# A change to a kernel

A Trainium2 kernel in raw Bass. Each change is traced through the code before it is run; then its result is given, and at the end why.

## The inputs

From the reference program:

~~~python
D_MODEL = 1024
BATCH = 1
SEQ = 512
DEPTH = 2
HEAD_DIM = 64
EPS = 1e-6
N_BRANCH = 3
CONV_WIDTH = D_MODEL
CONV_KERNEL = 31
RET_HEADS = 4
RET_QK_DIM = D_MODEL // RET_HEADS
RET_V_DIM = 2 * RET_QK_DIM
RET_CHUNK = 128
RET_THETA = 10000.0
ATTN_HEADS = D_MODEL // HEAD_DIM
ATTN_KV_HEADS = 4
ATTN_WINDOW = 128
ATTN_BLOCK = 128
ROPE_THETA = 500000.0
ROPE_DIM = HEAD_DIM // 4
IN_SPLITS = (
    2 * CONV_WIDTH,
    CONV_WIDTH,
    RET_HEADS * RET_QK_DIM,
    RET_HEADS * RET_QK_DIM,
    RET_HEADS * RET_V_DIM,
    RET_HEADS * RET_V_DIM,
    ATTN_HEADS * HEAD_DIM,
    ATTN_KV_HEADS * HEAD_DIM,
    ATTN_KV_HEADS * HEAD_DIM,
    ATTN_HEADS * HEAD_DIM,
    N_BRANCH * D_MODEL,
)
IN_WIDTH = sum(IN_SPLITS)
DEPTH_2 = 1
CHUNK = 64
GM_BLOCK = 128
GM_GROUP_DIM = 128
GM_WIDTH = D_MODEL
GM_GROUPS = GM_WIDTH // GM_GROUP_DIM
HG_DK = 128
HG_DV = 128
HG_HEADS = D_MODEL // 128
HG_KWIDTH = HG_HEADS * HG_DK
HG_WIDTH = HG_HEADS * HG_DV
HG_CHUNK = 16
def setup_inputs(seed=0):
    out = dict(first_inputs(seed))
    for name, value in second_inputs(seed + 1).items():
        if name != "x":
            out[name + "_2"] = value
    return out
def setup_inputs(seed=0):
    import zlib
    import numpy as np
    out = dict(_drawn_inputs(seed))
    spreads = {}
    factors = {'conv_b': 3.066,
     'conv_ln_g': 5.144,
     'conv_ln_b': 5.909,
     'q_norm_g': 8.0,
     'k_norm_g': 8.0,
     'attn_sink': 8.0}
    for name, (base, spread) in spreads.items():
        noise = np.random.default_rng([zlib.crc32(name.encode()), seed]).standard_normal(out[name].shape)
        drawn = base * np.exp(spread * noise) if base else spread * noise
        out[name] = __import__('jax').numpy.asarray(drawn.astype(out[name].dtype))
    for name, factor in factors.items():
        out[name] = (out[name] * factor).astype(out[name].dtype)
    return out
~~~

## The kernel

This version passes the check below. Parts that the changes do not touch are left out, as marked.

~~~python
import concourse.bass as bass
from concourse import mybir
from contextlib import ExitStack
P = 128
T = 512
PRIMED = 1
D = 1024
NT = D // P
DEPTH = 2
TAPS = 31
PAD = TAPS // 2
PARTNER = [r + 8 if r < 8 else r - 8 if r < 16 else r for r in range(32)]
# ... lines 13 to 18 stand in the diff
CHUNK16 = 16
SEGMENTS = (16, 32, 64, 128)
FF = 2816
FF_GROUPS = (8, 8, 6)
ALPHA = 2.0 ** 0.25
# ... lines 24 to 29 left out
BLOCK_G = DEPTH * LAYER_GROUPS
BLOCK_U = DEPTH * LAYER_USES
HG, GM_V, HG_OUT, GM_U, GM_OUT, MIX_OUT, PLE = (0, 8, 10, 14, 16, 20, 22)
N_SLABS = 4 * BLOCK_G + 4 * 22 + 2 + 8 + 2 * 22 + 8 * 3
C_NORM, C_CB, C_CG, C_CLB = 0, 8, 16, 24
C_DW = 32
C_BG = C_DW + 8 * TAPS
C_QG, C_KG = C_BG + 24, C_BG + 25
# ... lines 38 to 40 left out
B_LN0, B_IN, B_GM, B_LB, B_OG, B_LN1, B_LN2, B_PLE = 0, 16, 80, 96, 112, 120, 136, 152
NVEC2 = 160
U_SIZE = 14208
U_A, U_B, U_C, U_VT, U_SG, U_T, U_VF, U_DT = 0, 2048, 4096, 6144, 8192, 10240, 12288, 13312
def build(nc, ins, out, xsave):
    f32, f32r, i16, i32 = mybir.dt.float32, mybir.dt.float32r, mybir.dt.int16, mybir.dt.int32
    A = mybir.ActivationFunctionType
    O = mybir.AluOpType
    AX = mybir.AxisListType.X
    ctx = ExitStack()
    with ctx:
        def sb(name, shape, dt=f32):
            return ctx.enter_context(nc.sbuf_tensor(name, shape, dt))
# ... lines 54 to 56 left out
        hhi = sb("hhi", [P, NT, T], f32r)
        hlo = sb("hlo", [P, NT, T], f32r)
        zhi = sb("zhi", [P, NT, T], f32r)
        zlo = sb("zlo", [P, NT, T], f32r)
        cv = sb("cv", [P, NT, VW])
        yr = sb("yr", [P, NT, T])
# ... lines 63 to 65 left out
        ones = sb("ones", [P, P])
        blk64 = sb("blk64", [P, P])
        vec = sb("vec", [P, NVEC])
        vec2 = sb("vec2", [P, NVEC2])
# ... lines 70 to 72 left out
        U = sb("U", [P, U_SIZE])
        gem = ctx.enter_context(nc.psum_tensor("gem", [P, 4, T], f32))
        xp = ctx.enter_context(nc.psum_tensor("xp", [P, 4, T], f32))
        H = ((hhi, hlo), (zhi, zlo), (zhi, zlo))
        Z = ((zhi, zlo), (hhi, hlo), (hhi, hlo))
        def tiles(off, n, w=T):
# ... lines 79 to 86 left out
        QK, OT, ST, SG, TT, VF = (tiles(U_A, 4), tiles(U_B, 4), tiles(U_C, 4), tiles(U_SG, 4),
                                  tiles(U_T, 4), tiles(U_VF, 2))
        VT = tiles(U_VT, 4)
        DT = U[:, U_DT:U_DT + 896]
        RS = U[:, U_DT:U_DT + T]
        ROOT = xp[:, 3, :]
        KA = tiles(U_A, 2)
        VTA = tiles(U_VT, 4, 256)
        QR = [U[:, a:a + T] for a in (U_A + 2 * T, U_A + 3 * T, U_C, U_C + T,
                                      U_B, U_B + T, U_B + 2 * T, U_B + 3 * T)]
        NORMED = [KA[:, 0, :], KA[:, 1, :]] + QR
        RT = [U[:, a:a + T] for a in (U_C + 2 * T, U_SG + 2 * T, U_SG + 3 * T)]
        PB = [[U[:, U_T:U_T + T], U[:, U_T + T:U_T + 2 * T]],
              [U[:, U_T + 8 * P:U_T + 11 * P], U[:, U_T + 11 * P:U_T + 14 * P]],
              [U[:, U_T + 14 * P:U_T + 17 * P], U[:, U_T + 17 * P:U_T + 20 * P]]]
        PT = [[U[:, a + n * T:a + (n + 1) * T] for n in (2, 3)] for a in (U_C, U_SG)]
# ... lines 103 to 108 stand in the diff
        KT, VTK = tiles(11 * T, 4, P), tiles(12 * T, 4, P)
        KES, QDS = (dict(zip(SEGMENTS, [first] + [U[:, n * T:(n + 1) * T] for n in rest]))
                    for first, rest in ((KE, (14, 16, 18)), (QD, (15, 17, 19))))
        SS = tiles(20 * T, 3, P)
        at, DEC, KF, QF = 21 * T, {}, {}, {}
        for w in SEGMENTS:
            DEC[w], KF[w], QF[w] = (U[:, a:a + T // w] for a in range(at, at + 3 * T // w, T // w))
            at += 3 * T // w
        OH, OSQ, HT = (U[:, n * T:(n + 1) * T] for n in (22, 23, 24))
        VG = XC = tiles(0, 8)
        MG2 = PL = tiles(U_C, 8)
# ... lines 120 to 122 left out
        VNT = tiles(U_VF, 2)
        GW2 = tiles(U_SG + 1024, 2)
        NEGLG, NSK, DW = sm[:, 0:8], sm[:, 8:24], sm[:, 24:56]
        EPS, EPS5, ONE = sm[:, 56:57], sm[:, 57:58], sm[:, 58:59]
        MX, DEN = sm[:, 59:63], sm[:, 63:67]
        NM, SX, RSUM, ES = ([sm[:, c:c + 4], sm[:, c + 4:c + 8]] for c in (67, 75, 83, 91))
# ... lines 129 to 131 left out
        def sem(name):
            return ctx.enter_context(nc.semaphore(name))
        raw_in = [sem(f"raw_in{i}") for i in range(2)]
        hi_done, lo_done, slab_done = sem("hi_done"), sem("lo_done"), sem("slab_done")
        evac = [sem(f"evac{b}") for b in range(4)]
        const_in, x_in, x_out, tab_in, vec_in = (sem(n) for n in ("const_in", "x_in", "x_out", "tab_in", "vec_in"))
        x_first = [sem(f"x_first{i}") for i in range(4)]
# ... lines 139 to 146 stand in the diff
        layer_done, out_ready = sem("layer_done"), sem("out_ready")
        lg_ready, dt_arg, dt_ready, roped = sem("lg_ready"), sem("dt_arg"), sem("dt_ready"), sem("roped")
        v_done, v_sums, v_ready, score_done, st_ready = (sem(n) for n in (
            "v_done", "v_sums", "v_ready", "score_done", "st_ready"))
        vt_done, vt_ready = sem("vt_done"), sem("vt_ready")
        pv_done, o_ready, conv_done = sem("pv_done"), sem("o_ready"), sem("conv_done")
        osq, ossq, ovar, orstd = (sem(n) for n in ("osq", "ossq", "ovar", "orstd"))
        a_sq, a_ssq, a_rs, a_kn, a_rope = (sem(n) for n in ("a_sq", "a_ssq", "a_rs", "a_kn", "a_rope"))
        s_done, m_ready, p_exp, r_ready, p_ready0, p_ready1 = (sem(n) for n in (
            "s_done", "m_ready", "p_exp", "r_ready", "p_ready0", "p_ready1"))
        t_done, t_ready, ao_done, ao_read, th_ready = (sem(n) for n in (
            "t_done", "t_ready", "ao_done", "ao_read", "th_ready"))
        csum, cmean, cssq, cvar, crstd, cn, cs = (sem(n) for n in (
            "csum", "cmean", "cssq", "cvar", "crstd", "cn", "cs"))
        lb_arg, lb_exp, lb_ready = (sem(n) for n in ("lb_arg", "lb_exp", "lb_ready"))
        f_ready, lf_ready, scan_done, gap_ready, eb_ready, gap_exp, ke_ready, qd_ready = (sem(n) for n in (
            "f_ready", "lf_ready", "scan_done", "gap_ready", "eb_ready", "gap_exp", "ke_ready", "qd_ready"))
        klev_ready, lev_ready = sem("klev_ready"), sem("lev_ready")
        hg_t, hg_tr, hg_sc, hg_sel, hg_p, hg_up, hg_inter = (sem(n) for n in (
            "hg_t", "hg_tr", "hg_sc", "hg_sel", "hg_p", "hg_up", "hg_inter"))
        hg_osq, hg_var, hg_rstd = sem("hg_osq"), sem("hg_var"), sem("hg_rstd")
        vn_ready, vn_t, vnt_ready, gm_done, gm_read = (sem(n) for n in (
            "vn_ready", "vn_t", "vnt_ready", "gm_done", "gm_read"))
        sg_used = sem("sg_used")
# ... lines 171 to 174 left out
        def _(sp):
            W = ins["slabs"]
            sp.dma_start(raw[:, 0, :], W[0]).then_inc(raw_in[0], 16)
            for i in range(4):
                sp.dma_start(XN[:, 2 * i:2 * i + 2, :], ins["x"][:, 2 * i:2 * i + 2, :]).then_inc(x_first[i], 16)
            sp.dma_start(raw[:, 1, :], W[1]).then_inc(raw_in[1], 16)
            with sp.Fori(1, N_SLABS // 2) as g:
# ... lines 182 to 189 stand in the diff
        @block.gpsimd
        def _(pool):
            pool.memset(ones[:, :], 1.0).then_inc(consts, 1)
            pool.memset(EPS, RMS_EPS).then_inc(consts, 1)
            pool.memset(EPS5, LN_EPS).then_inc(consts, 1)
            pool.memset(ONE, 1.0).then_inc(consts, 1)
            pool.memset(cv[:, :, 0:PAD], 0.0).then_inc(consts, 1)
            pool.memset(cv[:, :, PAD + T:VW], 0.0).then_inc(consts, 1)
# ... lines 198 to 221 left out
            for L in range(DEPTH):
# ... lines 223 to 225 left out
                if L:
                    pool.wait_ge(z_ready, L * 40 + PRIMED)
                for h in range(2):
                    pool.memset(yr[:, 4 * h:4 * h + 4, :], 0.0).then_inc(yr_clear, 1)
                    low((clear + h) // 4, (clear + h) % 4)
                lows(clear + 2, first)
                for p in range(9):
                    if p:
                        probabilities(L, 3 * p - 1)
                    if p < 8:
                        low((first + p) // 4, (first + p) % 4)
# ... lines 237 to 242 stand in the diff
            pe.wait_ge(consts, 1)
            (hhi, hlo), (zhi, zlo) = H[DEPTH], Z[DEPTH]
            def gemm(G, k, outs, first=None):
                pe.wait_ge(lo_done, G * 4 + (k + 1))
                for bank, uses, terms in outs:
                    pe.wait_ge(evac[bank], uses + PRIMED)
                    for n, (r, hi, lo) in enumerate(terms):
                        if first is not None:
                            pe.wait_ge(first[0], first[1] + (n + 1))
                        wh = whi[:, k % 4, r * P:(r + 1) * P]
                        wl = wlo[:, k % 4, r * P:(r + 1) * P]
# ... lines 254 to 256 left out
                        mm = pe.matmul(o, wl, hi, start=False, stop=(n == len(terms) - 1))
                mm.then_inc(slab_done, 1)
            def forms(n):
# ... lines 260 to 266 left out
                def abreast(G, ks, uses, first, k0=0):
                    for r in range(NT):
                        pe.wait_ge(h_ready, first + (r + 1))
                        for k in ks:
# ... lines 271 to 273 left out
                            wh, wl = (w[:, k % 4, r * P:(r + 1) * P] for w in (whi, wlo))
# ... lines 275 to 277 left out
                            mm = pe.matmul(o, wl, hhi[:, r, :], start=False, stop=(r == NT - 1))
                            if r == NT - 1:
                                mm.then_inc(slab_done, 1)
                def half(G, k, uses, first=None):
                    gemm(G, k, [((2 * k + j) % 4, uses + (2 * k + j) // 4,
                                 [(4 * j + r, zhi[:, r, :], zlo[:, r, :]) for r in range(4)]) for j in range(2)], first)
                return hslab, zslab, abreast, half
            def square_sum(n, bank):
                pe.wait_ge(sq_sum, n + 1)
                pe.matmul(xp[:, bank, :], ones[:, :], TT[:, 2, :], start=True, stop=False)
                pe.wait_ge(sq_ready, 8 * n + 8)
                pe.matmul(xp[:, bank, :], ones[:, :], TT[:, 1, :], start=False, stop=True).then_inc(ssq, 1)
            def mean_sum(n):
                pe.wait_ge(ln_part, n + 1)
                pe.matmul(xp[:, 0, :], ones[:, :], TT[:, 3, :], start=True, stop=True).then_inc(ln_mean, 1)
# ... lines 293 to 301 stand in the diff
                hslab, zslab, abreast, half = forms(L)
                def plain_rows(i, a, b, arriving=False):
                    k = i % 4
                    for r in range(a, b):
                        if arriving:
                            pe.wait_ge(h_ready, L * 16 + (r + 1))
# ... lines 308 to 310 left out
                        wh, wl = (w[:, k, r * P:(r + 1) * P] for w in (whi, wlo))
                        pe.matmul(gem[:, k, :], wh, zhi[:, r, :], start=(r == 0), stop=False)
                        pe.matmul(gem[:, k, :], wh, zlo[:, r, :], start=False, stop=False)
                        mm = pe.matmul(gem[:, k, :], wl, zhi[:, r, :], start=False, stop=(r == NT - 1))
                        if r == NT - 1:
                            mm.then_inc(slab_done, 1)
# ... lines 317 to 338 left out
                def values(G, u):
                    for s in range(4):
                        pe.wait_ge(lo_done, G * 4 + (4 + s + 1))
                        for tb in range(4):
# ... lines 343 to 345 left out
                            for kt in range(2):
                                wh, wl = (w[:, s, kt * T:(kt + 1) * T] for w in (whi, wlo))
# ... lines 348 to 350 left out
                                mm = pe.matmul(o, hlo[:, k, c], wh, start=False, stop=(k == NT - 1))
# ... lines 352 to 354 left out
                def scores(hd, j):
# ... lines 356 to 360 left out
                    for r in range(2):
                        mm = pe.matmul(xp[:, 2 + j % 2, :], QK[:, 2 + r, j * P:(j + 1) * P], QK[:, r, :],
                                       start=(r == 0), stop=(r == 1))
                    mm.then_inc(score_done, 1)
                def pv(hd, v):
# ... lines 366 to 370 left out
                    for j in range(4):
                        mm = pe.matmul(xp[:, v % 2, :], VT[:, j, v * P:(v + 1) * P], ST[:, j, :],
# ... lines 373 to 417 left out
                for v in range(2):
                    pe.wait_ge(evac[2 + v], u + 2 + PRIMED)
                    for tb in range(4):
                        mm = pe.transpose(xp[:, 2 + v, tb * P:(tb + 1) * P],
# ... lines 422 to 431 left out
                def rows(k, a, b):
                    bank, use = (k, u) if k < 4 else (3, u + (k - 3))
                    for r in range(a, b):
# ... lines 435 to 437 left out
                        wh, wl = (w[:, k % 4, r * P:(r + 1) * P] for w in (whi, wlo))
# ... lines 439 to 441 left out
                        mm = pe.matmul(o, wl, hhi[:, r, :], start=False, stop=(r == NT - 1))
                        if r == NT - 1:
                            mm.then_inc(slab_done, 1)
                def qk(t):
# ... lines 446 to 456 left out
                    for n, cols in spans(c):
                        lo, hi = max(n - 1, 0), min(n + 2, 4)
                        for hf in range(2):
                            rows = slice(hf * 64, hf * 64 + 64)
                            mm = pe.matmul(scores_of(t, hf)[:, cols], QR[p][rows, n * P:(n + 1) * P],
# ... lines 462 to 566 left out
            def head_products(p, G, u, cuts):
                def rows(a, b):
                    for n in range(a, b):
# ... lines 570 to 573 left out
                        wh, wl = (w[:, k, r * P:(r + 1) * P] for w in (whi, wlo))
                        pe.matmul(gem[:, k, :], wh, hhi[:, r, :], start=(r == 0), stop=False)
                        pe.matmul(gem[:, k, :], wh, hlo[:, r, :], start=False, stop=False)
                        mm = pe.matmul(gem[:, k, :], wl, hhi[:, r, :], start=False, stop=(r == NT - 1))
                        if r == NT - 1:
                            mm.then_inc(slab_done, 1)
                def score(bank, keys, queries):
                    for tb in range(4):
                        c = slice(tb * P, (tb + 1) * P)
                        mm = pe.matmul(xp[:, bank, c], keys[:, c], queries[:, c], start=True, stop=True)
# ... lines 584 to 587 left out
                for n, src in enumerate((KES[P], VFH)):
                    for tb in range(4):
                        mm = pe.transpose(xp[:, n, tb * P:(tb + 1) * P], src[:, tb * P:(tb + 1) * P], ident[:, :])
# ... lines 591 to 603 left out
                for tb in range(3):
                    mm = pe.matmul(xp[:, 2, tb * P:(tb + 1) * P], KT[:, tb, :], VTK[:, tb, :], start=True, stop=True)
# ... lines 606 to 611 left out
                for tb in range(1, 4):
                    c = slice(tb * P, (tb + 1) * P)
                    mm = pe.matmul(xp[:, 3, c], SS[:, tb - 1, :], QDS[P][:, c], start=False, stop=(tb == 3),
# ... lines 615 to 640 left out
            def spatial(i):
# ... lines 642 to 644 left out
                for tb in range(4):
                    mm = pe.matmul(xp[:, 2 + i % 2, tb * P:(tb + 1) * P], VNT[:, i % 2, tb * P:(tb + 1) * P],
                                   GW[:, i, :], start=True, stop=True)
                mm.then_inc(gm_done, 1)
            for i in range(NT):
                hslab(BLOCK_G + GM_U, i, BLOCK_U + GM_U)
                pe.wait_ge(vn_ready, i + 1)
                for tb in range(4):
                    mm = pe.transpose(xp[:, i % 2, tb * P:(tb + 1) * P], VG[:, i, tb * P:(tb + 1) * P], ident[:, :])
                mm.then_inc(vn_t, 1)
                if i:
                    spatial(i - 1)
# ... lines 657 to 663 stand in the diff
                if i == 4:
                    mean_sum(2)
            Gp, up = BLOCK_G + PLE, BLOCK_U + PLE
            for k in range(2):
                pe.wait_ge(lo_done, Gp * 4 + (k + 1))
                pe.wait_ge(h_ready, 16 * DEPTH + 10)
                for j in range(4):
                    pe.wait_ge(evac[j], up + k + PRIMED)
# ... lines 672 to 680 stand in the diff
                        shifted_sums(2, XC[:, 7, :])
            abreast(Gp, range(2, 5), up + 2, 16 * DEPTH + 10, k0=2)
            for k in range(5, 10):
                hslab(Gp, k, up + 2, k0=2)
            m0, z0 = 0, Z0 + 24
            for n in FF_GROUPS:
                with pe.Fori(0, n // 2) as it:
                    for k in range(2, 6):
                        hslab(Gp + (it + (2 + m0 // 4)), k, up + (it + (4 + m0 // 4)), k0=2)
# ... lines 690 to 698 left out
        def _(act):
# ... lines 700 to 715 left out
            def read(k, dst, func, bias=0.0, scale=1.0, bank=None):
                b = k % 4 if bank is None else bank
                act.activation(dst, gem[:, b, :], func, bias=bias, scale=scale).then_inc(evac[b], 1)
            def log_exp():
                act.preload_act_table_set("natural_log_exp_and_others")
            def inv_sqrt(dst, src, n, eps, count):
                act.activation(dst, src, A.Ln, bias=eps, scale=1.0 / n)
                act.drain()
                act.activation(dst, dst, A.Exp, scale=-0.5).then_inc(count, 1)
            def square(n, i, src):
                if i >= 3:
                    act.wait_ge(sq_added, 5 * n + (i - 2))
                act.activation(TT[:, i % 2 if i else 2, :], src, A.Square).then_inc(sq_ready, 1)
            def norm_root(n, eps):
                act.wait_ge(ssq, n + 1)
                inv_sqrt(RS, xp[:, 0 if n < DEPTH else 2, :], D, eps, rstd)
# ... lines 732 to 746 stand in the diff
            log_exp()
            high(0, 0, False)
            for i in range(NT):
                if i % 2 == 0:
                    act.wait_ge(x_first[i // 2], 16)
                square(0, i, XN[:, i, :])
# ... lines 753 to 758 left out
            def layer(L):
# ... lines 760 to 762 left out
                act.wait_ge(ssq, L + 1)
# ... lines 764 to 907 left out
                def exps(t):
# ... lines 909 to 911 left out
                    for hf in range(2):
                        for b, (n, cols) in enumerate(spans(c)):
                            x = hf * k + b
                            act.activation(PB[c][hf][:, cols], scores_of(t, hf)[:, cols], A.Exp, bias=NM[i][:, x:x + 1],
                                           scale=0.125, accum_out=RSUM[i][:, x:x + 1])
# ... lines 917 to 964 left out
                def merged(use):
# ... lines 966 to 976 left out
                with act.Fori(0, 2) as it:
                    for k in range(4):
# ... lines 979 to 983 left out
                        act.activation(TT[:, 2 + k % 2, :], TT[:, k % 2, :], A.Silu,
                                       bias=vec[:, bass.ds(i + C_CLB, 1)], scale=vec[:, bass.ds(i + C_CG, 1)])\
# ... lines 986 to 1003 left out
                for i in range(NT):
# ... lines 1005 to 1011 left out
                    else:
                        for j in LN_TURNS[i]:
                            centered(0, j, XN[:, j, :])
                if L < DEPTH - 1:
                    act.wait_ge(layer_done, L + 1 + PRIMED)
                    act.dma_start(xsave[L + 1], XN).then_inc(x_out, 16)
            for L in range(DEPTH):
                layer(L)
            def col(c, i):
# ... lines 1021 to 1027 stand in the diff
            act.activation(LBT, LBT, A.Exp).then_inc(lb_exp, 1)
            f_n = B_IN + 24
            def el_f(G, hd, first=False):
                act.preload_act_table(A.Sigmoid)
# ... lines 1032 to 1041 left out
                act.activation(BC, F1, A.Ln).then_inc(lf_ready, 1)
# ... lines 1043 to 1124 left out
            for i in range(NT):
# ... lines 1126 to 1128 left out
                act.activation(VNT[:, i % 2, :], xp[:, i % 2, :], A.Copy).then_inc(vnt_ready, 1)
# ... lines 1130 to 1135 left out
            act.wait_ge(z_ready, DEPTH * 40 + 16 + PRIMED)
            act.dma_start(GW2, ins["p"]).then_inc(p_in, 16)
            log_exp()
            for i in range(NT):
                high(BLOCK_G + MIX_OUT + i // 4, i % 4 + 3)
                for j in LN_TURNS[i]:
                    centered(2, j, XC[:, j, :])
            Gp, up = BLOCK_G + PLE, BLOCK_U + PLE
            act.wait_ge(z_ready, DEPTH * 40 + 24 + PRIMED)
            high(Gp, 3)
            shifted_root(2)
            act.wait_ge(slab_done, Gp * 4 + 1 + PRIMED)
# ... lines 1148 to 1163 stand in the diff
                act.wait_ge(sg_used, max(k - 2 - 3, 0) + PRIMED)
                read(k, SGB[:, k % 4, :], A.Sigmoid, bias=col(B_PLE, k - 2))
            m0 = 0
            act.preload_act_table(A.Silu)
            for g, n in enumerate(FF_GROUPS):
                with act.Fori(0, n // 2) as it:
                    for k in range(2, 6):
                        Gf = Gp + (it + (2 + m0 // 4))
                        tick(Gf, k)
                        if k % 2 == 0:
                            act.wait_ge(z_ready, it * 2 + (DEPTH * 40 + 24 + sum(FF_GROUPS[:g])) + PRIMED)
# ... lines 1175 to 1177 left out
                if g < 2:
                    with act.Fori(0, 2) as it:
                        for k in range(2, 6):
                            high(Gp + (it + (2 + m0 // 4)), k + 3)
                else:
                    log_exp()
                    for i in range(NT):
                        if i < 5:
                            high(Gp + (2 + m0 // 4), i + 5)
                        for j in LN_TURNS[i]:
# ... lines 1188 to 1195 stand in the diff
            dve.sem_inc(z_ready, 1)
            dve.sem_inc(ke_ready, 1)
            dve.sem_inc(qd_ready, 1)
            dve.sem_inc(sg_used, 1)
            dve.sem_inc(layer_done, 1)
            dve.wait_ge(consts, 6)
            (hhi, hlo), (zhi, zlo) = H[DEPTH], Z[DEPTH]
            def split(hi, lo, src, count):
# ... lines 1204 to 1269 stand in the diff
                dve.wait_ge(p_hi, L * 8 + i + 1)
                stt(lo, XN[:, i, :], g, hi.bitcast(f32), O.mult, O.subtract).then_inc(h_ready, 1)
            dve.wait_ge(vec_in, 16)
# ... lines 1273 to 1278 left out
            def layer(L):
                g0, u0 = L * LAYER_GROUPS, L * LAYER_USES
                (hhi, hlo), (zhi, zlo) = H[L], Z[L]
                def product(G, k):
                    dve.wait_ge(slab_done, G * 4 + (k + 1) + PRIMED)
                def normed(tiles):
                    def rest(i):
                        dve.wait_ge(n_hi, L * 8 + i + 1)
                        tt(hlo[:, i, :], xp[:, 1 + i % 2, :], hhi[:, i, :].bitcast(f32), O.subtract).then_inc(h_ready, 1)
# ... lines 1288 to 1294 left out
                def scale(slabs):
# ... lines 1296 to 1595 left out
                with dve.Fori(0, 4) as it:
                    for k in (1, 3):
# ... lines 1598 to 1600 left out
                        tt(TT[:, k // 2, :], gem[:, k, :], SG[:, k // 2, :], O.mult).then_inc(evac[k], 1)
# ... lines 1602 to 1604 left out
                with dve.Fori(0, 2) as it:
                    for k in range(4):
                        i = it * 4 + k
                        dve.wait_ge(evac[k], u0 + (it + RET_GATE[1] + 1) + PRIMED)
                        tt(TT[:, k % 2, :], yr[:, i, :], SG[:, k, :], O.mult)
                        dve.drain()
                        tt(TT[:, k % 2, :], MG[:, i, :], TT[:, k % 2, :], O.add)
                        dve.drain()
                        split(zhi[:, i, :], zlo[:, i, :], TT[:, k % 2, :], z_ready)
                        dve.drain()
# ... lines 1615 to 1632 stand in the diff
                return vec2[:, c + i:c + i + 1] if isinstance(i, int) else vec2[:, bass.ds(i + c, 1)]
            def product(G, k):
                dve.wait_ge(slab_done, G * 4 + (k + 1) + PRIMED)
            l0, l1 = vec2[:, B_LB:B_LB + 8], vec2[:, B_LB + 8:B_LB + 16]
            tt(LB, l0, l1, O.max)
            dve.drain()
# ... lines 1639 to 1648 stand in the diff
            dve.reciprocal(OML, OML)
            dve.drain()
            tt(LB, LBT[:, 0:8], OML, O.mult)
            dve.drain()
            ts(OML, LB, -1.0, 1.0, O.mult, O.add).then_inc(lb_ready, 1)
            dve.wait_ge(tab_in, DEPTH * 32 + 16)
            dve.memset(U[:, 21 * T:22 * T], 1.0)
# ... lines 1656 to 1788 left out
            for i in range(NT):
# ... lines 1790 to 1794 left out
                tt(TT[:, 1, :], TT[:, 0, :], cv[:, i, 0:T], O.mult)
                dve.drain()
                split(zhi[:, i, :], zlo[:, i, :], TT[:, 1, :], z_ready)
                dve.drain()
            with dve.Fori(0, 3) as it:
                merge(BLOCK_G + (it + GM_OUT), BLOCK_U + (it + GM_OUT), lambda r: it * 2 + r, False)
# ... lines 1801 to 1825 stand in the diff
                tt(TT[:, k % 2, :], SGB[:, k % 4, :], PL[:, i, :], O.mult).then_inc(sg_used, 1)
                dve.drain()
                stt(cv[:, i, 0:T], yr[:, i, :], ALPHA, TT[:, k % 2, :], O.mult, O.add)
                dve.drain()
            m0, z0 = 0, 0
            for n in FF_GROUPS:
                with dve.Fori(0, n // 2) as it:
                    G, u = Gp + (it + (2 + m0 // 4)), up + (it + (4 + m0 // 4))
                    for k in (3, 5):
                        product(G, k)
                        dve.wait_ge(evac[(k - 1) % 4], u + 1 + PRIMED)
                        j = (k - 3) // 2
                        tt(TT[:, j, :], gem[:, k % 4, :], SGB[:, j, :], O.mult).then_inc(evac[k % 4], 1)
                        dve.drain()
                        split(zhi[:, it * 2 + j, :], zlo[:, it * 2 + j, :], TT[:, j, :], z_ready)
                        dve.drain()
                m0 += 2 * n
                def added(i):
# ... lines 1844 to 1858 stand in the diff
def kernel(**inputs):
    import numpy as np
    import concourse.bacc as bacc
# ... lines 1862 to 1950 left out
    vec2 = np.concatenate([cols(a[n]) for n in (
# ... lines 1952 to 1994 left out
~~~

## The check

Each version is built for the chip and then run in the instruction-level simulator with its race detector on. The run must end, and the outputs must be finite and agree with the reference within bounds. A version can fail by a data race, a semaphore race, a deadlock, NaN or inf, wrong values, a read of memory that it has not written, or a refusal by the build. The simulator fills memory that was never written with NaN and refuses most reads of bytes that still belong to an earlier tile.

## Change 1, to the kernel above

~~~diff
--- before.py
+++ after.py
@@ -13,6 +13,7 @@
 EARLY, EARLY_GLU, EARLY_PIECE = 4, 8, 12
 HEAD_CUT = 27
 PLAIN = 4
+LAST_ORDER = (0, 1, 2, 3, 7, 6, 5, 4)
 LN_TURNS = ((), (), (), (), (), (0, 1, 2, 3), (4,), (5, 6, 7))
 VW = T + 2 * PAD
 HEADS = 4
@@ -103,6 +104,7 @@
         TH = U[:, U_VT + 2 * T:U_VT + 3 * T]
         ZT = [U[:, U_VT + 3 * T:U_VT + 4 * T], U[:, U_VF + T:U_VF + 2 * T]]
         MG, XN = tiles(U_A, 8), tiles(U_C, 8)
+        DS = U[:, U_T:U_T + T]
         DSQ, VAR = U[:, U_VF:U_VF + T], U[:, U_VF + T:U_VF + 2 * T]
         F1, F2, BC, EB, ENB, E3, QS, KD = (U[:, n * T:(n + 1) * T] for n in range(8))
         KE, QD, VFH, SMK = (U[:, n * T:(n + 1) * T] for n in (8, 9, 10, 13))
@@ -139,8 +141,9 @@
         gm_in, gb_in, p_in, out_done = (sem(n) for n in ("gm_in", "gb_in", "p_in", "out_done"))
         consts, passed = sem("consts"), sem("passed")
         sq_ready, sq_added, sq_sum, ssq, rstd = (sem(n) for n in ("sq_ready", "sq_added", "sq_sum", "ssq", "rstd"))
-        ln_part, ln_mean, ln_cent, ln_rest, ln_off, ln_dsq, ln_var, ln_mul, ln_out = (sem(n) for n in (
-            "ln_part", "ln_mean", "ln_cent", "ln_rest", "ln_off", "ln_dsq", "ln_var", "ln_mul", "ln_out"))
+        ln_part, ln_mean, ln_cent, ln_rest, ln_off, ln_dsq, ln_var, ln_mul, ln_hi, ln_out = (sem(n) for n in (
+            "ln_part", "ln_mean", "ln_cent", "ln_rest", "ln_off", "ln_dsq", "ln_var", "ln_mul", "ln_hi", "ln_out"))
+        ds_ready, far_ready = sem("ds_ready"), sem("far_ready")
         h_ready, z_ready = sem("h_ready"), sem("z_ready")
         rs_ready, scaled, yr_clear = sem("rs_ready"), sem("scaled"), sem("yr_clear")
         p_hi, n_made, n_hi = sem("p_hi"), sem("n_made"), sem("n_hi")
@@ -182,8 +185,8 @@
                 for s in range(2):
                     sp.wait_ge(lo_done, g * 2 + (s - 1))
                     sp.dma_start(raw[:, s, :], W[g * 2 + s]).then_inc(raw_in[s], 16)
-            for i in range(NT):
-                sp.wait_ge(out_ready, i + 1)
+            for n, i in enumerate(LAST_ORDER):
+                sp.wait_ge(out_ready, n + 1)
                 sp.dma_start(out[i], yr[:, i, :]).then_inc(out_done, 16)
             sp.wait_ge(out_done, 16 * NT)
             sp.wait_ge(x_out, 16 * (DEPTH - 1))
@@ -237,6 +240,9 @@
                         probabilities(L, 3 * p + 1)
                 at = first + 8
             lows(at, N_SLABS)
+            pool.wait_ge(ds_ready, 1)
+            for i in LAST_ORDER[4:]:
+                pool.tensor_tensor(cv[:, i, 0:T], cv[:, i, 0:T], DS, O.add).then_inc(far_ready, 1)
         @block.tensor
         def _(pe):
             pe.sem_inc(slab_done, 1)
@@ -293,9 +299,12 @@
             def shifted_sums(n, last):
                 pe.wait_ge(ln_rest, (0, None, 1, 2)[n] + 1)
                 pe.matmul(xp[:, 1, :], ones[:, :], TT[:, 3, :], start=True, stop=False)
+                pe.wait_ge(sq_sum, DEPTH + n + 1)
+                pe.matmul(xp[:, 2, :], ones[:, :], TT[:, 2, :], start=True, stop=False)
                 pe.wait_ge(ln_cent, 8 * n + 8)
                 pe.matmul(xp[:, 1, :], ones[:, :], last, start=False, stop=True).then_inc(ln_off, 1)
-                square_sum(DEPTH + n, 2)
+                pe.wait_ge(sq_ready, 8 * (DEPTH + n) + 8)
+                pe.matmul(xp[:, 2, :], ones[:, :], TT[:, 1, :], start=False, stop=True).then_inc(ssq, 1)
             def layer(L):
                 g0, u0 = L * LAYER_GROUPS, L * LAYER_USES
                 (hhi, hlo), (zhi, zlo) = H[L], Z[L]
@@ -657,7 +666,7 @@
             spatial(7)
             with pe.Fori(0, 4) as it:
                 branch_out(BLOCK_G + (it + GM_OUT), BLOCK_U + (it + GM_OUT), (z_ready, Z0 + 8 + PRIMED))
-            merged = [(r, (hhi if r < 6 else zhi)[:, r, :], (hlo if r < 6 else zlo)[:, r, :]) for r in range(NT)]
+            merged = [(r, hhi[:, r, :], hlo[:, r, :]) for r in range(NT)]
             for i in range(NT):
                 gemm(BLOCK_G + MIX_OUT + i // 4, i % 4, [(i % 4, BLOCK_U + MIX_OUT + i // 4, merged)],
                      (z_ready, Z0 + 16 + PRIMED) if i == 0 else None)
@@ -672,9 +681,9 @@
                     for r in range(2):
                         wh, wl = (w[:, k, (2 * j + r) * P:(2 * j + r + 1) * P] for w in (whi, wlo))
                         o = gem[:, j, :]
-                        pe.matmul(o, wh, hhi[:, 6 + r, :], start=(r == 0), stop=False)
-                        pe.matmul(o, wh, hlo[:, 6 + r, :], start=False, stop=False)
-                        mm = pe.matmul(o, wl, hhi[:, 6 + r, :], start=False, stop=(r == 1))
+                        pe.matmul(o, wh, zhi[:, r, :], start=(r == 0), stop=False)
+                        pe.matmul(o, wh, zlo[:, r, :], start=False, stop=False)
+                        mm = pe.matmul(o, wl, zhi[:, r, :], start=False, stop=(r == 1))
                     if j == 3:
                         mm.then_inc(slab_done, 1)
                     if k == 0 and j == 1:
@@ -732,15 +741,22 @@
             def shifted_root(n):
                 act.wait_ge(ln_off, (0, None, 1, 2)[n] + 1)
                 act.activation(DSQ, xp[:, 1, :], A.Square, scale=1.0 / D).then_inc(ln_dsq, 1)
+                if n == 3:
+                    act.activation(DS, xp[:, 1, :], A.Copy, scale=-1.0 / D).then_inc(ds_ready, 1)
                 act.wait_ge(ln_var, (0, None, 1, 2)[n] + 1)
-                inv_sqrt(RS, VAR, 1.0, EPS5, rstd)
+                act.activation(RS, VAR, A.Ln, bias=EPS5)
+                act.drain()
+                act.activation(ROOT, RS, A.Exp, scale=-0.5).then_inc(rstd, 1)
             def centered(n, i, src):
                 act.wait_ge(ln_cent, 8 * n + i + 1)
                 square(DEPTH + n, i, src)
-            def affine(n, i, src, gcol, count=None):
-                act.wait_ge(ln_mul, (0, None, 8, 16)[n] + i + 1)
-                act.activation(yr[:, i, :], src, A.Identity, bias=vec2[:, gcol + NT + i:gcol + NT + i + 1],
-                               scale=vec2[:, gcol + i:gcol + i + 1]).then_inc(ln_out if count is None else count, 1)
+            def ln_high(n, i, src, gcol):
+                act.wait_ge(ln_mul, (0, None, 8)[n] + i + 1)
+                act.activation(H[DEPTH][0][:, i, :], src, A.Identity, bias=vec2[:, gcol + NT + i:gcol + NT + i + 1])\
+                    .then_inc(ln_hi, 1)
+            def ln_whole(i, src, gcol, count):
+                act.activation(yr[:, i, :], src, A.Identity, bias=vec2[:, gcol + NT + i:gcol + NT + i + 1])\
+                    .then_inc(count, 1)
             def plain_high(L, i):
                 act.activation(Z[L][0][:, i, :], XN[:, i, :], A.Copy, scale=vec[:, C_NORM + i:C_NORM + i + 1])\
                     .then_inc(p_hi, 1)
@@ -1021,7 +1037,8 @@
                 return vec2[:, c + i:c + i + 1] if isinstance(i, int) else vec2[:, bass.ds(i + c, 1)]
             shifted_root(0)
             for i in range(NT):
-                affine(0, i, XN[:, i, :], B_LN0)
+                ln_high(0, i, XN[:, i, :], B_LN0)
+                ln_whole(i, XN[:, i, :], B_LN0, ln_out)
                 if i == 1:
                     high(BLOCK_G + HG, 3)
             act.wait_ge(lb_arg, 1)
@@ -1148,16 +1165,19 @@
             read(0, PL[:, 0, :], A.Copy)
             high(Gp, 4)
             read(1, PL[:, 1, :], A.Copy)
-            affine(2, 0, XC[:, 0, :], B_LN1)
+            ln_high(2, 0, XC[:, 0, :], B_LN1)
             read(2, PL[:, 2, :], A.Copy)
-            affine(2, 1, XC[:, 1, :], B_LN1)
+            ln_high(2, 1, XC[:, 1, :], B_LN1)
             read(3, PL[:, 3, :], A.Copy)
-            affine(2, 2, XC[:, 2, :], B_LN1)
+            ln_high(2, 2, XC[:, 2, :], B_LN1)
             act.wait_ge(slab_done, Gp * 4 + 2 + PRIMED)
             for j in (2, 3, 0, 1):
                 read(j, PL[:, 4 + j, :], A.Copy)
             for i in range(3, NT):
-                affine(2, i, XC[:, i, :], B_LN1)
+                ln_high(2, i, XC[:, i, :], B_LN1)
+                ln_whole(i - 3, XC[:, i - 3, :], B_LN1, ln_out)
+            for i in range(5, NT):
+                ln_whole(i, XC[:, i, :], B_LN1, ln_out)
             act.preload_act_table(A.Sigmoid)
             for k in range(2, 10):
                 tick(Gp, k)
@@ -1188,8 +1208,9 @@
                             centered(3, j, cv[:, j, 0:T])
                 m0 += 8
             shifted_root(3)
-            for i in range(NT):
-                affine(3, i, cv[:, i, 0:T], B_LN2, out_ready)
+            for n, i in enumerate(LAST_ORDER):
+                act.wait_ge(ln_mul, 16 + n + 1)
+                ln_whole(i, cv[:, i, 0:T], B_LN2, out_ready)
         @block.vector
         def _(dve):
             tt, ts, stt = dve.tensor_tensor, dve.tensor_scalar, dve.scalar_tensor_tensor
@@ -1204,66 +1225,81 @@
                 dve.tensor_copy(hi, src)
                 dve.drain()
                 tt(lo, src, hi.bitcast(f32), O.subtract).then_inc(count, 1)
+            def ln_bank(n, i):
+                return (2 + i if n == 3 else i) % 4
             def add_square(n, i):
                 dve.drain()
                 dve.wait_ge(sq_ready, 8 * n + i + 1)
                 tt(TT[:, 2, :], TT[:, 2, :], TT[:, i % 2, :], O.add).then_inc(sq_added if i < 6 else sq_sum, 1)
-            def ln_tiles(n, src, make):
-                def center(i):
-                    stt(src(i), xp[:, 0, :], -2.0 / D, src(i), O.mult, O.add).then_inc(ln_cent, 1)
+            def ln_tiles(n, src, make, off):
+                def lessened(x, by):
+                    return stt(x, xp[:, 0, :], -2.0 / (D * by), x, O.mult, O.add)
+                def made(i):
+                    make(i).then_inc(ln_cent, 1)
+                    dve.drain().then_inc(evac[ln_bank(n, i)], 1)
                 for i in range(4):
-                    make(i)
+                    make(i).then_inc(evac[ln_bank(n, i)], 1)
                     dve.drain()
                     if i == 1:
                         tt(TT[:, 3, :], src(0), src(1), O.add)
                     elif i > 1:
                         last = tt(TT[:, 3, :], TT[:, 3, :], src(i), O.add)
                 last.then_inc(ln_part, 1)
-                make(4)
+                make(4).then_inc(evac[ln_bank(n, 4)], 1)
                 dve.wait_ge(ln_mean, n + 1)
                 dve.drain()
                 for i in range(5):
-                    center(i)
+                    lessened(src(i), 1.0).then_inc(ln_cent, 1)
+                for i in range(5, NT):
+                    lessened(*off(i))
                 for i in (1, 2, 3):
                     add_square(DEPTH + n, i)
-                make(5)
-                dve.drain()
-                center(5)
-                dve.drain()
+                made(5)
                 tt(TT[:, 3, :], src(4), src(5), O.add)
                 add_square(DEPTH + n, 4)
-                make(6)
-                dve.drain()
-                center(6)
-                dve.drain()
+                made(6)
                 tt(TT[:, 3, :], TT[:, 3, :], src(6), O.add).then_inc(ln_rest, 1)
                 add_square(DEPTH + n, 5)
                 add_square(DEPTH + n, 6)
-                make(7)
-                dve.drain()
-                center(7)
-                dve.drain()
-            def ln_shifted(n, src, each=None):
-                def shift(i):
-                    stt(src(i), xp[:, 1, :], -1.0 / D, src(i), O.mult, O.add)
+                made(7)
+            def ln_shift(src, i):
+                stt(src(i), xp[:, 1, :], -1.0 / D, src(i), O.mult, O.add)
+            def ln_times(src, i, gcol):
+                stt(src(i), src(i), vec2[:, gcol + i:gcol + i + 1], ROOT, O.mult, O.mult).then_inc(ln_mul, 1)
+            def ln_root(n, src):
                 m = (0, None, 1, 2)[n]
+                dve.wait_ge(ln_off, m + 1)
+                ln_shift(src, 0)
                 dve.wait_ge(ln_dsq, m + 1)
                 dve.wait_ge(ssq, DEPTH + n + 1)
                 stt(VAR, xp[:, 2, :], 1.0 / D, DSQ, O.mult, O.subtract).then_inc(ln_var, 1)
-                shift(0)
-                shift(1)
+                ln_shift(src, 1)
+                ln_shift(src, 2)
                 dve.drain()
                 dve.wait_ge(rstd, DEPTH + n + 1)
-                for i in range(NT + 1):
-                    if i < NT:
-                        tt(src(i), src(i), RS, O.mult).then_inc(ln_mul, 1)
-                    if i < 6:
-                        shift(2 + i)
-                    if each and i:
-                        dve.wait_ge(ln_out, (0, None, 8)[n] + i)
-                        each(i - 1)
-                    elif i < 6:
-                        dve.drain()
+            def ln_halves(n, src, gcol):
+                def rest(i):
+                    dve.wait_ge(ln_hi, (0, None, 8)[n] + i + 1)
+                    stt(H[DEPTH][1][:, i, :], src(i), vec2[:, gcol + NT + i:gcol + NT + i + 1],
+                        H[DEPTH][0][:, i, :].bitcast(f32), O.add, O.subtract).then_inc(h_ready, 1)
+                ln_times(src, 0, gcol)
+                for i in range(NT):
+                    if i + 1 < NT:
+                        ln_times(src, i + 1, gcol)
+                    rest(i)
+                    if i + 3 < NT:
+                        ln_shift(src, i + 3)
+                        dve.drain()
+                dve.wait_ge(ln_out, (0, None, 8)[n] + NT)
+            def ln_last(src, gcol):
+                for i in range(3):
+                    ln_times(src, i, gcol)
+                ln_shift(src, 3)
+                dve.drain()
+                ln_times(src, 3, gcol)
+                for n, i in enumerate(LAST_ORDER[4:]):
+                    dve.wait_ge(far_ready, n + 1)
+                    ln_times(src, i, gcol)
             def plain_split(L, i):
                 g = vec[:, C_NORM + i:C_NORM + i + 1]
                 hi, lo = (t[:, i, :] for t in Z[L])
@@ -1615,18 +1651,18 @@
                 dve.wait_ge(x_in, L * 16 + 16)
                 def residual(i):
                     product(g0 + W_OUT[0] + i // 4, i % 4)
-                    tt(XN[:, i, :], gem[:, i % 4, :], XN[:, i, :], O.add).then_inc(evac[i % 4], 1)
+                    return tt(XN[:, i, :], gem[:, i % 4, :], XN[:, i, :], O.add)
                 if L < DEPTH - 1:
                     dve.wait_ge(vec_in, (L + 1) * 16 + 16)
                     for i in range(NT):
-                        residual(i)
+                        residual(i).then_inc(evac[i % 4], 1)
                         dve.drain()
                         if 0 < i < 7:
                             add_square(L + 1, i)
                         plain_split(L + 1, i)
                     dve.drain().then_inc(layer_done, 1)
                 else:
-                    ln_tiles(0, lambda i: XN[:, i, :], residual)
+                    ln_tiles(0, lambda i: XN[:, i, :], residual, lambda i: (XN[:, i, :], 1.0))
             for L in range(DEPTH):
                 layer(L)
             def col(c, i):
@@ -1639,10 +1675,8 @@
             tt(LBT[:, 0:8], l0, LB, O.subtract)
             tt(LBT[:, 8:16], l1, LB, O.subtract).then_inc(lb_arg, 1)
             ts(NBF, vec2[:, B_IN + 24:B_IN + 32], -1.0, None, O.mult)
-            def h_split(i):
-                dve.drain()
-                split(hhi[:, i, :], hlo[:, i, :], yr[:, i, :], h_ready)
-            ln_shifted(0, lambda i: XN[:, i, :], h_split)
+            ln_root(0, lambda i: XN[:, i, :])
+            ln_halves(0, lambda i: XN[:, i, :], B_LN0)
             dve.wait_ge(lb_exp, 1)
             tt(OML, LBT[:, 0:8], LBT[:, 8:16], O.add)
             dve.drain()
@@ -1801,25 +1835,20 @@
             G, u = BLOCK_G + GM_OUT + 3, BLOCK_U + GM_OUT + 3
             merge(G, u, lambda r: 6 + r, False, (1,))
             product(G, 2)
-            for i in range(6):
+            for i in range(7):
                 split(hhi[:, i, :], hlo[:, i, :], MG2[:, i, :], z_ready)
             merge(G, u, lambda r: 6 + r, False, (3,))
-            for i in range(6, NT):
-                split(zhi[:, i, :], zlo[:, i, :], MG2[:, i, :], z_ready)
+            split(hhi[:, 7, :], hlo[:, 7, :], MG2[:, 7, :], z_ready)
             dve.wait_ge(p_in, 16)
             for i in range(2):
-                split(hhi[:, 6 + i, :], hlo[:, 6 + i, :], GW2[:, i, :], h_ready)
+                split(zhi[:, i, :], zlo[:, i, :], GW2[:, i, :], h_ready)
             def mixed(i):
                 product(BLOCK_G + MIX_OUT + i // 4, i % 4)
-                stt(XC[:, i, :], yr[:, i, :], ALPHA, gem[:, i % 4, :], O.mult, O.add).then_inc(evac[i % 4], 1)
-            ln_tiles(2, lambda i: XC[:, i, :], mixed)
+                return stt(XC[:, i, :], yr[:, i, :], ALPHA, gem[:, i % 4, :], O.mult, O.add)
+            ln_tiles(2, lambda i: XC[:, i, :], mixed, lambda i: (yr[:, i, :], ALPHA))
             Gp, up = BLOCK_G + PLE, BLOCK_U + PLE
-            def h_last(i):
-                if i == 6:
-                    product(Gp, 1)
-                h_split(i)
-            ln_shifted(2, lambda i: XC[:, i, :], h_last)
-            dve.drain()
+            ln_root(2, lambda i: XC[:, i, :])
+            ln_halves(2, lambda i: XC[:, i, :], B_LN1)
             for k in range(2, 10):
                 i = k - 2
                 dve.wait_ge(evac[k % 4], up + 3 + (k - 2) // 4 + PRIMED)
@@ -1844,15 +1873,16 @@
                     k = 2 + i % 4
                     product(Gp + (2 + m0 // 4) + i // 4, k)
                     y = cv[:, i, 0:T]
-                    tt(y, gem[:, k % 4, :], y, O.add).then_inc(evac[k % 4], 1)
+                    return tt(y, gem[:, k % 4, :], y, O.add)
                 if m0 + 8 < 2 * sum(FF_GROUPS) + 24:
                     for i in range(NT):
-                        added(i)
+                        added(i).then_inc(evac[(2 + i) % 4], 1)
                     dve.drain()
                 else:
-                    ln_tiles(3, lambda i: cv[:, i, 0:T], added)
+                    ln_tiles(3, lambda i: cv[:, i, 0:T], added, lambda i: (cv[:, i, 0:T], 1.0))
                 m0 += 8
-            ln_shifted(3, lambda i: cv[:, i, 0:T])
+            ln_root(3, lambda i: cv[:, i, 0:T])
+            ln_last(lambda i: cv[:, i, 0:T], B_LN2)
 def _matmul_layout(m, cols=None):
     k, n = m.shape
     return m.reshape(k // P, P, n // P, P).transpose(2, 1, 0, 3)
~~~

### Trace

1. Hunks in order.
- `LAST_ORDER`: output order 0,1,2,3,7,6,5,4.
- `DS = U[:, U_T:U_T + T]`: the same bytes as `TT[:, 0, :]`.
- New semaphores `ln_hi`, `ds_ready`, `far_ready`.
- Sync: stores follow `LAST_ORDER`, waiting on `out_ready`.
- Pool: four `tensor_tensor` on `cv` and `DS`.
- PE `shifted_sums`: `xp` banks 1 and 2 interleaved.
- PE `merged`: all in `hhi/hlo`. The PLE products read `zhi/zlo[:, 0:2]`.
- Scalar `shifted_root`: writes `DS`, `RS`, `ROOT` (`xp` bank 3).
- Scalar `ln_high`, `ln_whole` replace `affine` at three sites.
- Vector `ln_tiles` (`lessened`, `made`), `ln_root`, `ln_halves`, `ln_last`; `evac` increments move to callers; splits retargeted.

2. Operand legality. The Pool op reads `cv` and `DS`, both SBUF; the Trainium skill (PSUM — Partial Sum Buffer) bars GpSimd only from PSUM and lets a Vector instruction take one PSUM tensor input. `ln_times` has `ROOT` as its one PSUM tensor, `lessened` has `xp[:, 0, :]`, `rest` has none. `ROOT` is written as fp32. `ln_high` writes an f32r tile, the same form as `plain_high`. Two banks in `shifted_sums` hold separate groups, each begun with `start=True`. Legal throughout.

3. `evac` counts. For n=0,2 `ln_bank` is `i % 4`; for n=3 it is `(2 + i) % 4`, equal to `k % 4` in `added` (i=0→2, i=2→0, i=7→1). Tiles 0..4 increment on the instruction, 5..7 on the drain. Eight increments per call, as before.

4. `ln_cent`. Five from `lessened(src(i), 1.0)`, three from `made`: 8 per call, in tile order 0..7. `centered` waits `8n+i+1`; for i=5, n=2 this is 22, given by `made(5)`. For n=2 the base of 16 needs eight further increments from left-out lines; the base is unchanged by the diff.

5. Values of `lessened(*off(i))`. For n=2: `yr -= 2·sum/(D·ALPHA)`, then `mixed` gives `ALPHA·yr + gem - 2·sum/D`, matching the old `center`. For n=0 and n=3 the subtraction precedes the add on the same tile. Is the write ordered before `make(5)` reads it? `add_square` begins with `dve.drain()` and three of them stand between. Is `yr` needed unshifted later? Tiles 5..7 are rewritten by `ln_whole` before the PLE loop. Values hold.

6. After `made(5)` the drain precedes `tt(TT[:, 3, :], src(4), src(5), O.add)`. After `made(7)` likewise, before `ln_root`. `ln_shift(src, 0)` rewrites `src(0)` after `ln_off`; Scalar's square of tile 0 read it, and `add_square(.., 1)` waited `sq_ready` ≥ base+2, which covers it. Tile 7 is PE's `last`, read before `ln_off`, and squared before `ssq`, which `ln_root` waits on. Ordered.

7. PSUM banks in `ln_root`. Vector runs `dve.wait_ge(ln_off, m + 1)` then `ln_shift(src, 0)`, which reads `xp[:, 1, :]`. Scalar runs `act.wait_ge(ln_off, ...)` then `act.activation(DSQ, xp[:, 1, :], A.Square, ...)`. Both are released by the same increment, value 1 for n=0, 2 for n=2, 3 for n=3. The old code waited `ln_dsq` before any `shift`; the new code places that wait after the first shift. Can anything else separate them? Vector's last wait before is on `slab_done` in `made(7)`, earlier than `ln_off`; Scalar's read waits on nothing from this Vector instruction. The Trainium skill (PSUM — Partial Sum Buffer) states that two engines on one bank and quadrant at once collide, a ScalarE read with a VectorE read included, and that colliding readers get wrong data. Both reads span all 128 partitions of bank 1. This is an unordered bank conflict, first at n=0.

8. The same bank at n=3. `act.activation(DS, xp[:, 1, :], A.Copy, ...)` follows the instruction that increments `ln_dsq`. Vector waits `ln_dsq` and `ssq`, then runs `ln_shift(src, 1)` and `(src, 2)` on bank 1, with no wait on `ds_ready`. A second conflict on bank 1. `ln_shift(src, 3)` comes after `rstd`, which Scalar gives later behind `act.drain()`, so that one is ordered.

9. `DS` over `TT[:, 0, :]`. Last writer is square i=6, last reader is Vector's `add_square(.., 6)`, which increments `sq_sum`. PE waits `sq_sum` before the matmul that increments `ln_off`, and Scalar waits `ln_off`. The reordered `shifted_sums` thus closes it. No deadlock arises: `add_square(6)` precedes `made(7)`, and `ln_cent` 8n+8 follows.

10. `ROOT` in bank 3. Scalar writes it, increments `rstd`; Vector waits `rstd` before the first `ln_times`. Earlier PE and reader use of bank 3 in attention and `spatial` lies before the merges that feed this norm. After n=0, PE's later writes to bank 3 follow products that need `h_ready` for all eight tiles, given after every `ln_times`. The deciding attention lines are left out.

11. `ln_halves` by hand. `ln_times(0)`; i=0: `ln_times(1)`, `rest(0)` waits `ln_hi` 1, shift 3, drain; i=2: `ln_times(3)` after that drain; i=4: `ln_times(5)`, shift 7, drain; i=6: `ln_times(7)`; i=7: `rest(7)`. `rest(i)` reads `src(i)` written by `ln_times(i)`, ordered through `ln_mul` → `ln_high` → `ln_hi`. `ln_mul` totals 8, 16, then 24; the final wait `16 + n + 1` follows `LAST_ORDER`, as `ln_last` does. `ln_out` reaches 8 and 16 (five plus three `ln_whole`). After n=2 `rest(7)` reads `XC[:, 7]`; the removed drain is replaced by the `ln_out` wait, and the following ops write `TT` and `cv`, while `XC = tiles(0, 8)` spans 0..4095 and `TT` starts at 10240.

12. `ln_high(2, i)` overwrites `hhi`, read by the MIX_OUT gemms. `mixed(7)` waited for the last slab, ahead of `ln_mul`. The PLE k=0,1 products now read `zhi`, so dropping `product(Gp, 1)` is safe for `hhi`. Scalar's `ln_high(2, 0)` needs `ln_mul` 9, needing only `rstd`, already given. No cycle.

13. Splits. `hhi[:, 6]` is written after `product(G, 2)`; `hhi[:, 7]` and `zhi[:, 0:2]` after `merge(.., (3,))`, whose body is left out. The old code wrote `zhi[:, 6]`, `zhi[:, 7]` at that point. `z_ready` and `h_ready` counts are unchanged: 7+1 and 2. Later FF writes to `zhi` follow products after the PLE slabs.

14. Pool. It waits `ds_ready`, which descends from `ln_off` and so from `made(7)`. Scalar's square of `cv[:, 7]` precedes the `DS` copy in Scalar's queue; `ds_ready` is a completion increment of a later instruction, and `ln_off` does not cover that square. This rests on in-order completion on Scalar, a lesser risk than step 7. Vector waits `far_ready` n+1 for tiles 7,6,5,4.

15. Weighing. Counts, values and legality hold. The fault of step 7 is present on every schedule, since no semaphore orders Scalar's and Vector's reads of `xp` bank 1 after `ln_off`; step 8 repeats it later. The forecast is a PSUM bank conflict in `ln_root(0, ...)`.

Verdict before the run: it fails with a data race (chance of passing: 42 in 100).

### Result

The version failed with a data race.

~~~text
PsumBankConflict: PSUM bank conflict (core 0): Activation READ(xp) and the earlier DVE READ(xp) both use PSUM bank 5, partitions 0-31, and nothing orders them: the earlier instruction is DVE instruction #1966 and engine Activation is only synchronized with DVE instructions through #1961.
Prior Instruction I-17333 : DVE TensorScalarPtr wait:S[ln_off]>=1 out=[dt.float32@U_set+4096:[[14208, 128], [1, 512]]] in=[dt.float32@xp_set+512:[[2048, 128], [1, 512]], -0.0009765625, dt.float32@U_set+4096:[[14208, 128], [1, 512]]] op0=AluOpType.mult reverse0=False op1=AluOpType.add reverse1=False apply_transpose=False is_tensor_scalar_addr=False is_scalar_tensor_tensor=True is_tensor_tensor_scan=False negate_second_output=False 
Current Instruction I-12785 : ACT Activation wait:S[ln_off]>=1 out=[dt.float32@U_set+12288:[[14208, 128], [1, 512]]] in=[dt.float32@xp_set+512:[[2048, 128], [1, 512]], 0, 0.0009765625, 0] func=ActivationFunctionType.Square  update:S[ln_dsq]++1
~~~

## Trying a fix

Step 7 found this fault: DVE instruction #1966 is `ln_shift(src, 0)`, released by `S[ln_off]>=1` together with Scalar's `DSQ` square, both reading bank 5, `xp[:, 1, :]`. Vector must start after Scalar's last read: `ln_dsq`, and `ds_ready` at n=3, the slip of step 8.

~~~diff
--- before.py
+++ after.py
@@ -1269,7 +1269,8 @@
             def ln_root(n, src):
                 m = (0, None, 1, 2)[n]
-                dve.wait_ge(ln_off, m + 1)
+                dve.wait_ge(ln_dsq, m + 1)
+                if n == 3:
+                    dve.wait_ge(ds_ready, 1)
                 ln_shift(src, 0)
-                dve.wait_ge(ln_dsq, m + 1)
                 dve.wait_ge(ssq, DEPTH + n + 1)
                 stt(VAR, xp[:, 2, :], 1.0 / D, DSQ, O.mult, O.subtract).then_inc(ln_var, 1)
~~~

Scalar waits for `ln_off` before `DSQ`, so `ln_dsq` carries that order to Vector and every shift follows Scalar's read. At n=3 `ds_ready` covers the `DS` copy, which waits on nothing from Vector, so no cycle arises. No count changes. The remaining risk is a later fault that the first one hid, in the Pool adds, the reuse of `ROOT` in bank 3, or left-out lines; it seems smaller than the chance of a pass. Chance of passing: 77 in 100.

The patched version passed the check.

The run confirms that the `ln_dsq` and `ds_ready` waits satisfy the check; the patched version was not run on a chip. The patch cures the fault. It gives up the overlap of `ln_shift(src, 0)` with Scalar's `DSQ` read, and at n=3 it also holds the bank 2 read for `VAR` until the `DS` copy is done. The `ds_ready` wait was not tested alone.

## Why change 1 failed

The Trainium skill (PSUM — Partial Sum Buffer) gives the deciding rule: two engines may not use one bank and quadrant at once, even when both only read.

Before the change, `dve.wait_ge(ln_dsq, m + 1)` stood ahead of `shift(0)` and protected the bank; Scalar made no `DS` copy from it.

A chip can go wrong too: by that page, reads that overlap in time raise `PSUM_COLLISION` and mostly return wrong data.

The trace in hindsight. Step 7 decided it, with the pair, the bank and n=0 right.

The second conflict of step 8 holds by the code, but no run showed it by itself: the first run stopped at n=0, and the patched version already waits on `ds_ready` before the n=3 shifts.

Step 14's doubt about Scalar's square of `cv[:, 7]` against the Pool write is untouched by the failure. The patched version keeps that order and the check accepts it, which settles nothing about the chip.

Steps 4, 10 and 13 rested on left-out lines: the `ln_cent` base of 16, earlier use of bank 3, and the body of `merge`.

To carry over. When a PSUM read is moved earlier, or a new one is added on another engine, list every engine that reads or writes that bank in the same 32-partition quadrants. A wait on the producer's semaphore does not separate two readers; one must be ordered after the other's completion, for example by a wait on its increment or through a chain of waits.
